# A change to a kernel

A Trainium2 kernel in Tile for eight cores. Each change is traced through the code before it is run; then its result is given, and at the end why.

## The reference

~~~python
import math
import jax
import jax.numpy as jnp
from jax import lax
import numpy as np
D_MODEL = 1024
BATCH = 1
SEQ = 512
DEPTH = 1
PLE_DIM = 256
POOL_WIDTH = D_MODEL // 2
POOL_GROUPS = 4
POOL_GROUP_DIM = POOL_WIDTH // POOL_GROUPS
POOL_WINDOWS = (2, 4, 8, 16)
SB_HEAD_DIM = 64
SB_HEADS = (D_MODEL // 2) // SB_HEAD_DIM
SB_WIDTH = SB_HEADS * SB_HEAD_DIM
Q_BLOCK = 128
N_BRANCHES = 2
OFF_Q = POOL_WIDTH
OFF_K = OFF_Q + SB_WIDTH
OFF_V = OFF_K + SB_WIDTH
OFF_GATE = OFF_V + SB_WIDTH
IN_WIDTH = OFF_GATE + N_BRANCHES * D_MODEL
N_GROUPS = 4
EXPERTS_PER_GROUP = 8
TOP_K_IN_GROUP = 2
D_EXPERT = D_MODEL // 2
LN_EPS = 1e-5
DEEPNORM_ALPHA = (2.0 * DEPTH) ** 0.25
DEEPNORM_BETA = (8.0 * DEPTH) ** -0.25
kernel_name = "hybrid_pool_stickbreak_hmoe_deepnorm"
def layer_norm(x, g, b):
    xf = x.astype(jnp.float32)
    mu = jnp.mean(xf, axis=-1, keepdims=True)
    var = jnp.mean(jnp.square(xf - mu), axis=-1, keepdims=True)
    y = (xf - mu) * lax.rsqrt(var + LN_EPS)
    return (y * g.astype(jnp.float32) + b.astype(jnp.float32)).astype(x.dtype)
def pool_mixer(u, w_pool, pool_scale):
    bsz, seq, _ = u.shape
    uf = u.astype(jnp.float32)
    csum = jnp.pad(jnp.cumsum(uf, axis=1), ((0, 0), (1, 0), (0, 0)))
    pos = jnp.arange(1, seq + 1, dtype=jnp.float32)
    outs = []
    for g, w in enumerate(POOL_WINDOWS):
        sl = slice(g * POOL_GROUP_DIM, (g + 1) * POOL_GROUP_DIM)
        cg = csum[..., sl]
        lo = jnp.pad(cg, ((0, 0), (w - 1, 0), (0, 0)))[:, :seq]
        cnt = jnp.minimum(pos, float(w))[None, :, None]
        outs.append((cg[:, 1:] - lo) / cnt - uf[..., sl])
    pooled = jnp.stack(outs, axis=2).astype(u.dtype)
    mixed = jnp.einsum('bsgc,gcd->bsgd', pooled, w_pool).reshape(bsz, seq, POOL_WIDTH)
    return mixed * pool_scale
def stick_breaking_attention(q, k, v):
    seq = q.shape[2]
    scale = 1.0 / math.sqrt(q.shape[-1])
    outs = []
    for qb in range(seq // Q_BLOCK):
        start = qb * Q_BLOCK
        end = start + Q_BLOCK
        qf = q[:, :, start:end].astype(jnp.float32)
        kf = k[:, :, :end].astype(jnp.float32)
        z = jnp.einsum('bhqd,bhkd->bhqk', qf, kf) * scale
        qpos = jnp.arange(start, end)
        kpos = jnp.arange(end)
        causal = kpos[None, :] < qpos[:, None]
        log_beta = jax.nn.log_sigmoid(z)
        log_rem = jnp.where(causal, jax.nn.log_sigmoid(-z), 0.0)
        later = lax.cumsum(log_rem, axis=3, reverse=True) - log_rem
        a = jnp.where(causal, jnp.exp(log_beta + later), 0.0)
        outs.append(jnp.einsum('bhqk,bhkd->bhqd', a.astype(v.dtype), v[:, :, :end]))
    return jnp.concatenate(outs, axis=2)
def hierarchical_moe(x, w_rg, b_rg, w_re, b_re, w_eg, w_eu, w_ed):
    bsz, seq, d = x.shape
    xt = x.reshape(-1, d)
    xf = xt.astype(jnp.float32)
    group_probs = jax.nn.softmax(xf @ w_rg.astype(jnp.float32) + b_rg.astype(jnp.float32), axis=-1)
    g_idx = jnp.argmax(group_probs, axis=-1)
    g_prob = jnp.take_along_axis(group_probs, g_idx[:, None], axis=1)[:, 0]
    expert_logits = jnp.einsum('td,gde->tge', xf, w_re.astype(jnp.float32)) + b_re.astype(jnp.float32)
    sel_logits = jnp.take_along_axis(expert_logits, g_idx[:, None, None], axis=1)[:, 0]
    top_vals, top_idx = lax.top_k(sel_logits, TOP_K_IN_GROUP)
    top_w = jax.nn.softmax(top_vals, axis=-1) * g_prob[:, None]
    within = jnp.sum(jax.nn.one_hot(top_idx, EXPERTS_PER_GROUP, dtype=jnp.float32) * top_w[..., None], axis=1)
    combine = (jax.nn.one_hot(g_idx, N_GROUPS, dtype=jnp.float32)[:, :, None] * within[:, None, :]).astype(x.dtype)
    y = jnp.zeros_like(xt)
    for g in range(N_GROUPS):
        for e in range(EXPERTS_PER_GROUP):
            h = jax.nn.silu(xt @ w_eg[g, e]) * (xt @ w_eu[g, e])
            y = y + (h @ w_ed[g, e]) * combine[:, g, e, None]
    return y.reshape(bsz, seq, d)
def setup_float32(seed: int = 0) -> dict:
    key = jax.random.key(0)
    ks = jax.random.split(key, 24)
    L, D = DEPTH, D_MODEL
    def nrm(k, shape, scale):
        return jax.random.normal(k, shape, jnp.float32) * scale
    col_scale = jnp.concatenate([
        jnp.ones((POOL_WIDTH + 2 * SB_WIDTH,), jnp.float32),
        jnp.full((SB_WIDTH,), DEEPNORM_BETA, jnp.float32),
        jnp.ones((N_BRANCHES * D,), jnp.float32)])
    return {
        "x": nrm(ks[0], (BATCH, SEQ, D), 1.0),
        "p": nrm(ks[1], (DEPTH, BATCH, SEQ, PLE_DIM), 1.0),
        "w_in": nrm(ks[2], (L, D, IN_WIDTH), D ** -0.5) * col_scale,
        "w_pool": nrm(ks[3], (L, POOL_GROUPS, POOL_GROUP_DIM, POOL_GROUP_DIM), POOL_GROUP_DIM ** -0.5),
        "pool_scale": 1.0 + nrm(ks[4], (L, POOL_WIDTH), 0.1),
        "w_pu": nrm(ks[5], (L, POOL_WIDTH, D), DEEPNORM_BETA * POOL_WIDTH ** -0.5),
        "w_au": nrm(ks[6], (L, SB_WIDTH, D), DEEPNORM_BETA * SB_WIDTH ** -0.5),
        "w_o": nrm(ks[7], (L, D, D), DEEPNORM_BETA * D ** -0.5),
        "ln1_g": 1.0 + nrm(ks[8], (L, D), 0.02),
        "ln1_b": nrm(ks[9], (L, D), 0.02),
        "w_rg": nrm(ks[10], (L, D, N_GROUPS), D ** -0.5),
        "b_rg": nrm(ks[11], (L, N_GROUPS), 0.01),
        "w_re": nrm(ks[12], (L, N_GROUPS, D, EXPERTS_PER_GROUP), D ** -0.5),
        "b_re": nrm(ks[13], (L, N_GROUPS, EXPERTS_PER_GROUP), 0.01),
        "w_eg": nrm(ks[14], (L, N_GROUPS, EXPERTS_PER_GROUP, D, D_EXPERT), DEEPNORM_BETA * D ** -0.5),
        "w_eu": nrm(ks[15], (L, N_GROUPS, EXPERTS_PER_GROUP, D, D_EXPERT), DEEPNORM_BETA * D ** -0.5),
        "w_ed": nrm(ks[16], (L, N_GROUPS, EXPERTS_PER_GROUP, D_EXPERT, D), DEEPNORM_BETA * D_EXPERT ** -0.5),
        "w_pg": nrm(ks[17], (L, D, D), D ** -0.5),
        "w_pp": nrm(ks[18], (L, PLE_DIM, D), DEEPNORM_BETA * PLE_DIM ** -0.5),
        "ln2_g": 1.0 + nrm(ks[19], (L, D), 0.02),
        "ln2_b": nrm(ks[20], (L, D), 0.02),
    }
def reference_float32(x, p, w_in, w_pool, pool_scale, w_pu, w_au, w_o, ln1_g, ln1_b,
              w_rg, b_rg, w_re, b_re, w_eg, w_eu, w_ed, w_pg, w_pp, ln2_g, ln2_b):
    bsz, seq, d = x.shape
    for i in range(DEPTH):
        proj = x @ w_in[i]
        u_pool = proj[..., :OFF_Q]
        q = proj[..., OFF_Q:OFF_K].reshape(bsz, seq, SB_HEADS, SB_HEAD_DIM).transpose(0, 2, 1, 3)
        k = proj[..., OFF_K:OFF_V].reshape(bsz, seq, SB_HEADS, SB_HEAD_DIM).transpose(0, 2, 1, 3)
        v = proj[..., OFF_V:OFF_GATE].reshape(bsz, seq, SB_HEADS, SB_HEAD_DIM).transpose(0, 2, 1, 3)
        gates = jax.nn.sigmoid(proj[..., OFF_GATE:].astype(jnp.float32)).astype(x.dtype)
        gates = gates.reshape(bsz, seq, N_BRANCHES, d)
        pool_out = pool_mixer(u_pool, w_pool[i], pool_scale[i])
        attn_out = stick_breaking_attention(q, k, v).transpose(0, 2, 1, 3).reshape(bsz, seq, SB_WIDTH)
        merged = gates[:, :, 0] * (pool_out @ w_pu[i]) + gates[:, :, 1] * (attn_out @ w_au[i])
        x = layer_norm(DEEPNORM_ALPHA * x + merged @ w_o[i], ln1_g[i], ln1_b[i])
        moe_out = hierarchical_moe(x, w_rg[i], b_rg[i], w_re[i], b_re[i], w_eg[i], w_eu[i], w_ed[i])
        ple = jax.nn.sigmoid(x @ w_pg[i]) * (p[i] @ w_pp[i])
        x = layer_norm(DEEPNORM_ALPHA * x + moe_out + ple, ln2_g[i], ln2_b[i])
    return x
_drawn_inputs = setup_float32
def setup_float32(seed=0):
    import zlib
    import numpy as np
    out = dict(_drawn_inputs(seed))
    spreads = {}
    factors = {'pool_scale': 4.084,
     'ln1_g': 2.983,
     'ln1_b': 2.861,
     'b_rg': 29.469,
     'b_re': 23.484,
     'ln2_g': 8.039,
     'ln2_b': 8.368}
    for name, (base, spread) in spreads.items():
        noise = np.random.default_rng([zlib.crc32(name.encode()), seed]).standard_normal(out[name].shape)
        drawn = base * np.exp(spread * noise) if base else spread * noise
        out[name] = jnp.asarray(drawn.astype(out[name].dtype))
    for name, factor in factors.items():
        out[name] = (out[name] * factor).astype(out[name].dtype)
    return out
def setup_inputs():
    return {k: jnp.asarray(v).astype(jnp.bfloat16) for k, v in setup_float32(0).items()}
def reference(**inputs):
    out = reference_float32(**{k: v.astype(jnp.float32) for k, v in inputs.items()})
    return jax.tree.map(lambda v: v.astype(jnp.bfloat16), out)
~~~

## The kernel

This version passes the check below.

~~~python
import numpy as np
import ml_dtypes
from concourse import mybir
import concourse.bass as bass
ALL = ("core_a", "core_b", "hbm")
BF = mybir.dt.bfloat16
F32 = mybir.dt.float32
U32 = mybir.dt.uint32
A = mybir.AluOpType
F = mybir.ActivationFunctionType
AX = mybir.AxisListType
ds = bass.ds
ALPHA = 2.0 ** 0.25
ALPHA_HI = float(np.float32(ALPHA).astype(ml_dtypes.bfloat16))
ALPHA_LO = ALPHA - ALPHA_HI
EPS = 1e-5
CAP = 64
LIM = CAP
DEPTH = 1 << 20
G8 = [list(range(8))]
def input_shard_spec():
    return {
        "w_pu": (None, None, ALL),
        "w_au": (None, None, ALL),
        "w_eg": (None, None, ALL, None, None),
        "w_eu": (None, None, ALL, None, None),
        "w_ed": (None, None, ALL, None, None),
        "w_pg": (None, None, ALL),
        "w_pp": (None, None, ALL),
    }
def _tables():
    desc = np.tile(np.array([4, 3, 2, 1, 0, 1, 2, 3, 4, 5, 6, 7])[None, :], (128, 1))
    gbase = np.tile(np.tile(np.arange(4) * CAP + 1, 4)[None, :], (128, 1))
    half = np.tile(np.array([-0.5, 0.0, EPS, 0.0])[None, :], (128, 1))
    cf = np.concatenate([desc, gbase, half], axis=1).astype(np.float32)
    bands = []
    for c in range(8):
        w = 2 << (c // 2)
        t = np.arange(512)
        cnt = np.minimum(t + 1, w)
        b = ((t[:, None] > t[None, :] - w) & (t[:, None] <= t[None, :])).astype(np.float64)
        b -= np.diag(cnt)
        b = np.concatenate([b[0:128, 0:128], b[128:256, 128:256], b[0:128, 128:256]], axis=1).astype(ml_dtypes.bfloat16)
        inv = np.tile((1.0 / cnt[:32]).astype(np.float32)[None, :], (128, 1))
        bands.append(np.concatenate([b, inv.view(ml_dtypes.bfloat16)], axis=1))
    return cf, np.stack(bands)
def kernel(tc, ins, outs):
    nc = tc.nc
    out = outs[0]
    cf_np, band_np = _tables()
    cf_d = nc.inline_tensor(cf_np, "ccf")
    band_d = nc.inline_tensor(band_np, "cband")
    x, p = ins["x"], ins["p"]
    w_in = ins["w_in"]
    with tc.sbuf_pool(name="sb", bufs=1) as sb, tc.psum_pool(name="ps", bufs=7) as pp, tc.psum_pool(name="pz", bufs=1) as pz:
        def T(shape, dt, name, tag=None):
            return sb.tile(shape, dt, name=name, tag=tag or name)
        def P(shape=(128, 512), dt=F32):
            return pp.tile(list(shape), dt, name="ps", tag="ps")
        force = {"on": False, "last": None}
        def in_order(i):
            if force["on"]:
                if force["last"] is not None:
                    after(i, force["last"])
                force["last"] = i
            return i
        def mm(*a, **k):
            return in_order(nc.tensor.matmul(*a, **k))
        def transpose(*a):
            return in_order(nc.tensor.transpose(*a))
        flow = []
        ctxs = {}
        def enter(cm):
            cc = cm.__enter__()
            ctxs[id(cc)] = cm
            return cc
        def leave(cc):
            ctxs[id(cc)].__exit__(None, None, None)
        def ld(out, in_, nbytes=1 << 16, depth=DEPTH, **kw):
            d = nc.sync.dma_start(out=out, in_=in_, **kw)
            flow.append((d, nbytes))
            tot = 0
            for e, b in reversed(flow[:-1]):
                tot += b
                if tot >= depth:
                    tc.add_manual_dep(d.ins, e.ins.name, mybir.DependencyInfo(mybir.DependencyClass.Sync, mybir.DependencyReason.DATA), reason="dma depth")
                    break
        def send(cc, k, dst, srcs, **pat):
            tot = 0
            for o, i in srcs:
                tot += cc.remote_dma_broadcast_einops(o, i, remote_sem=cc.sems[k], **pat)
            cc.wait_inc(cc.sems[k], tot, acquire=[dst])
        zt = T([128, 512], BF, "zt")
        nc.vector.memset(zt[:], 0.0)
        def warm(n, rhs=None, lhs=None):
            pd = P()
            lhs = zt[:, 0:128] if lhs is None else lhs
            for _ in range(n):
                mm(pd[0:lhs.shape[-1], :], lhs, zt[:] if rhs is None else rhs, start=True, stop=True)
        def after(late, early):
            tc.add_manual_dep(late.ins, early.ins.name, mybir.DependencyInfo(mybir.DependencyClass.NoSync, mybir.DependencyReason.SCHED_ONLY), reason="order")
        warm(9)
        lnr = T([128, 4, 1024], BF, "lnr", "weg2")
        nc.vector.memset(lnr[:], 0.0)
        xT = T([128, 8, 512], BF, "xT", "r0")
        pida = nc.scalar.partition_id()
        pid = nc.sync.partition_id()
        for h in range(2):
            nc.sync.dma_start_transpose(out=xT[:, 4 * h:4 * h + 4, :], in_=x[0, :, h * 512:(h + 1) * 512])
        w_sb = T([128, 8, 512], BF, "w_sb", "r1")
        def win(c0, n, off, per):
            nc.scalar.dma_start(
                out=w_sb[:, :, c0:c0 + n],
                in_=w_in[0, :, ds(pida * per + off, n)].rearrange("(k p) c -> p k c", p=128),
            )
        win(0, 64, 512, 64)
        win(64, 64, 1024, 64)
        win(128, 64, 0, 64)
        win(192, 64, 1536, 64)
        win(256, 128, 2048, 128)
        win(384, 128, 3072, 128)
        cf = T([128, 32], F32, "cf")
        psc = T([4, 128], BF, "psc")
        wrg = T([128, 2, 16], BF, "wrg")
        rb = T([64, 36], BF, "rb")
        cb = T([128, 512], BF, "cb")
        ident, tri, iota = cb[:, 0:128], cb[:, 128:256], cb[:, 256:512]
        band = T([128, 448], BF, "band")
        ld(band[:], band_d[ds(pid, 1), :, :].rearrange("o p f -> (o p) f"), nbytes=114688)
        inv = band[0:64, 384:448].bitcast(F32)
        wpool = T([128, 4, 128], BF, "wpool")
        ld(wpool[:], ins["w_pool"][0].rearrange("g (p b) d -> (g p) b d", b=4), nbytes=131072)
        w_pu = T([128, 4, 128], BF, "w_pu")
        ld(w_pu[:], ins["w_pu"][0].rearrange("(g p) d -> p g d", p=128), nbytes=262144)
        w_au = T([128, 4, 128], BF, "w_au")
        ld(w_au[:], ins["w_au"][0].rearrange("(p b) d -> p b d", b=4), nbytes=131072)
        desc4, iota8 = cf[0:64, 0:4], cf[0:64, 4:12]
        gbase, mhalf, epsv = cf[:, 12:28], cf[:, 28:29], cf[:, 29:31]
        xo = T([128, 512], BF, "xo")
        for h in range(2):
            ld(xo[h * 64:(h + 1) * 64, :], x[0, ds(pid * 64, 64), h * 512:(h + 1) * 512])
        w_o = T([128, 8, 1024], BF, "w_o", "big1")
        small = [(lnr[0:1, j, :], ins[nm][0:1, :]) for j, nm in enumerate(("ln1_g", "ln1_b", "ln2_g", "ln2_b"))]
        small += [
            (cf[:], cf_d[:, :]),
            (wrg[:], ins["w_rg"][0].rearrange("(h q k) g -> q h (k g)", q=128, k=4)),
            (rb[:, 0:4], ins["b_rg"][0:1, :].to_broadcast([64, 4])),
            (rb[:, 4:36], ins["b_re"][0:1, :, :].rearrange("o g e -> o (g e)").to_broadcast([64, 32])),
        ]
        ld(psc[:], ins["pool_scale"][0, :].rearrange("(g p) -> g p", p=128), nbytes=1 << 12)
        for j in range(8):
            ld(w_o[:, j, :], ins["w_o"][0, 128 * j:128 * j + 128], nbytes=1 << 18)
            for o, i in small[j:j + 1] if j < 7 else small[7:]:
                ld(o, i, nbytes=1 << 12, allow_slow_non_contiguous=True)
        w_pg = T([128, 8, 128], BF, "w_pg")
        ld(w_pg[:], ins["w_pg"][0].rearrange("(p k) c -> p k c", k=8), nbytes=1 << 18)
        w_pp = T([128, 2, 128], BF, "w_pp")
        p4 = T([128, 4, 256], BF, "p4")
        wre = T([128, 2, 4, 32], BF, "wre")
        small = [(wre[:, h], ins["w_re"][0, :, h * 512:(h + 1) * 512, :].rearrange("g (q k) e -> q g (k e)", k=4)) for h in range(2)]
        small += [(w_pp[:], ins["w_pp"][0].rearrange("(p k) c -> p k c", k=2))]
        small += [(p4[:, b, :], p[0, 0].rearrange("(r b a) f -> r b a f", b=4, a=16)[:, b]) for b in range(4)]
        weg, weu, wed = [], [], []
        gu3 = T([128, 2, 8, 512], BF, "gu3", "big1")
        for g in range(4):
            a = T([128, 8, 512], BF, f"weg{g}") if g < 3 else gu3[:, 0]
            b = T([128, 8, 512], BF, f"weu{g}") if g < 3 else gu3[:, 1]
            d = T([128, 4, 1024], BF, f"wed{g}")
            weg.append(a)
            weu.append(b)
            wed.append(d)
        for g in range(4):
            for src, dst in (("w_eg", weg[g]), ("w_eu", weu[g])):
                n = 2
                for j in range(0, 8, n):
                    ld(dst[:, j:j + n, :], ins[src][0, g, 0, 128 * j:128 * (j + n)].rearrange("(k p) f -> p k f", p=128), nbytes=n << 17)
                    if small:
                        ld(*small.pop(0), allow_slow_non_contiguous=True)
        for q in range(2):
            for n in range(4):
                for g in (2 * q, 2 * q + 1):
                    ld(wed[g][:, :, n * 256:(n + 1) * 256], ins["w_ed"][0, g, 0, :, n * 256:(n + 1) * 256].rearrange("(k p) d -> p k d", p=128), nbytes=1 << 18)
        ones = T([128, 128], BF, "ones")
        nc.gpsimd.memset(cb[:, 0:256], 0.0)
        nc.gpsimd.affine_select(out=ident, in_=ident, pattern=[[-1, 128]], compare_op=A.not_equal, fill=1.0, base=0, channel_multiplier=1)
        nc.gpsimd.affine_select(out=tri, in_=tri, pattern=[[-1, 128]], compare_op=A.is_ge, fill=1.0, base=0, channel_multiplier=1)
        nc.gpsimd.iota(out=iota, pattern=[[1, 256]], base=1, channel_multiplier=0, allow_small_or_imprecise_dtypes=True)
        nc.gpsimd.memset(ones[:], 1.0)
        mask = T([128, 512], BF, "mask")
        nc.gpsimd.memset(mask[:], 0.0)
        nc.gpsimd.affine_select(out=mask[:, 384:512], in_=mask[:, 384:512], pattern=[[-1, 128]], compare_op=A.is_gt, fill=1.0, base=0, channel_multiplier=1)
        Pt = []
        for i in range(4):
            n = 128 * (i + 1)
            t = T([128, n + 1], F32, f"Pt{i}")
            nc.gpsimd.memset(t[:, n:n + 1], 1.0)
            Pt.append(t)
        idh = T([128, 128], BF, "idh")
        idl = T([128, 128], BF, "idl")
        idf = T([128, 128], BF, "idf")
        ident32 = T([128, 128], F32, "ident32")
        pairm = T([128, 2, 64], F32, "pairm")
        nc.gpsimd.tensor_copy(out=ident32[:], in_=ident)
        nc.gpsimd.tensor_scalar(out=idh[:], in0=ident32[:], scalar1=ALPHA_HI, scalar2=None, op0=A.mult)
        nc.gpsimd.tensor_scalar(out=idl[:], in0=ident32[:], scalar1=ALPHA_LO, scalar2=None, op0=A.mult)
        nc.gpsimd.tensor_scalar(out=idf[:], in0=ident32[:], scalar1=0.5, scalar2=None, op0=A.mult)
        nc.gpsimd.tensor_tensor(out=pairm[:, 0, :], in0=ident32[:, 0:64], in1=ident32[:, 64:128], op=A.add)
        nc.gpsimd.tensor_scalar(out=pairm[:, 0, :], in0=pairm[:, 0, :], scalar1=0.5, scalar2=None, op0=A.mult)
        nc.gpsimd.tensor_copy(out=pairm[:, 1, :], in_=pairm[:, 0, :])
        pairmv = pairm[:].rearrange("p a b -> p (a b)")
        pr = T([128, 4, 512], BF, "pr", "xa")
        nc.gpsimd.tensor_copy(out=pr[0:1, 0, 1:2], in_=xT[0:1, 7, 0:1])
        pqk = P()
        force["on"] = True
        for k in range(8):
            mm(pqk[:], w_sb[:, k, 0:128], xT[:, k, :], start=k == 0, stop=k == 7)
            if k == 3:
                warm(5, xT[:, 0, :])
        qT = T([64, 512], BF, "qT")
        kT = T([64, 512], BF, "kT")
        nc.vector.tensor_copy(out=qT[:], in_=pqk[0:64, :])
        nc.scalar.copy(out=kT[:], in_=pqk[64:128, :])
        puv = P((128, 4, 128))
        uv = T([128, 4, 128], BF, "uv")
        def uv_mm(i):
            for k in range(8):
                mm(puv[:, i, :], xT[:, k, i * 128:(i + 1) * 128], w_sb[:, k, 128:256], start=k == 0, stop=k == 7)
        ar3 = T([128, 4, 256], BF, "ar3")
        ar1 = T([128, 4, 256], BF, "ar1")
        t0r = T([128, 8, 64], BF, "t0r")
        t1r = T([128, 8, 64], BF, "t1r")
        c1 = enter(tc.collective(replica_groups=G8, shared_outs=[pr[:], ar3[:], ar1[:], t0r[:], t1r[:]], sems=5))
        pair = dict(repeat="R (a b) t -> S (R a) b t", sizes={"a": 16, "b": 4})
        ats = {}
        sgs = {}
        def zs(i):
            n = 128 * (i + 1)
            z = P()
            mm(z[:, 0:n], qT[:, i * 128:(i + 1) * 128], kT[:, 0:n], start=True, stop=True)
            sgs[i] = T([128, n], F32, f"sg{i}")
            nc.scalar.activation(out=sgs[i][:], in_=z[:, 0:n], func=F.Sigmoid, scale=-0.125)
        def stick(i):
            n = 128 * (i + 1)
            sc = nc.vector.tensor_tensor_scan(
                out=Pt[i][:, 0:n][:, ::-1], data0=sgs[i][:, ::-1], data1=mask[:, 512 - n:512][:, ::-1], initial=1.0, op0=A.mult, op1=A.max)
            a = T([128, n], BF, f"a{i}")
            nc.vector.tensor_tensor(out=a[:], in0=Pt[i][:, 1:n + 1], in1=Pt[i][:, 0:n], op=A.subtract)
            ats[i] = a
            return sc
        uv_mm(0)
        uv_mm(1)
        nc.vector.tensor_copy(out=uv[:, 0:2, :], in_=puv[:, 0:2, :])
        zs(3)
        stick(3)
        uv_mm(2)
        uv_mm(3)
        nc.scalar.copy(out=uv[:, 2:4, :], in_=puv[:, 2:4, :])
        zs(2)
        zs(1)
        zs(0)
        ppl = P((64, 4, 128))
        for t in range(4):
            mm(ppl[:, t, :], uv[:, t, 0:64], band[:, 0:128] if t == 0 else band[:, 128:256], start=True, stop=t == 0)
            if t:
                mm(ppl[:, t, :], uv[:, t - 1, 0:64], band[:, 256:384], start=False, stop=True)
        stick(2)
        ps_ = T([64, 512], BF, "ps_")
        pplf = ppl[:].rearrange("p a t -> p (a t)")
        tt32 = nc.vector.tensor_tensor(out=ps_[:, 0:32], in0=pplf[:, 0:32], in1=inv, op=A.mult)
        after(stick(1), tt32)
        stick(0)
        nc.scalar.activation(out=ps_[:, 32:512], in_=pplf[:, 32:512], func=F.Copy, scale=inv[:, 31:32])
        send(c1, 0, pr[:], [(pr[:], ps_[:])], **pair)
        G = [T([128, 512], F32, f"G{j}") for j in range(2)]
        pgs = [P(), P()]
        def gate_mm(j, lo, hi):
            for k in range(lo, hi):
                mm(pgs[j][:], w_sb[:, k, 256 + j * 128:384 + j * 128], xT[:, k, :], start=k == 0, stop=k == 7)
        ars = []
        pav = P((64, 512))
        att = {}
        def tr(i):
            pt = P((128, 4, 128), BF)
            for j in range(i + 1):
                transpose(pt[:, j, :], ats[i][:, j * 128:(j + 1) * 128], ident)
            att[i] = T([128, i + 1, 128], BF, f"at{i}")
            nc.scalar.copy(out=att[i][:], in_=pt[:, 0:i + 1, :])
        def av(i):
            for j in range(i + 1):
                mm(pav[:, i * 128:(i + 1) * 128], uv[:, j, 64:128], att[i][:, j, :], start=j == 0, stop=j == i, skip_group_check=True)
            if i % 2 == 0:
                lo = 128 * i
                As = T([64, 256], BF, f"As{i}")
                nc.vector.tensor_copy(out=As[:], in_=pav[:, lo:lo + 256])
                ar = ar3 if i else ar1
                send(c1, 1 if i else 2, ar[:], [(ar[:], As[:])], **pair)
                ars.append((lo, ar))
        gate_mm(0, 0, 8)
        nc.scalar.activation(out=G[0][:], in_=pgs[0][:], func=F.Sigmoid)
        tr(3)
        ppc = P((128, 4), BF)
        transpose(ppc[:], psc[:], cb[0:4, 0:4])
        psct = T([128, 4], BF, "psct")
        nc.scalar.copy(out=psct[:], in_=ppc[:])
        w_ps = T([128, 4, 128], BF, "w_ps")
        nc.gpsimd.tensor_tensor(out=w_ps[:], in0=w_pu[:], in1=psct[:].unsqueeze(2).to_broadcast([128, 4, 128]), op=A.mult)
        pwt = P((128, 4, 128), BF)
        for b in range(4):
            transpose(pwt[:, b, :], wpool[:, b, :], ident)
        wpT = T([128, 4, 128], BF, "wpT")
        nc.scalar.copy(out=wpT[:], in_=pwt[:])
        gate_mm(1, 0, 2)
        av(3)
        tr(2)
        gate_mm(1, 2, 4)
        av(2)
        tr(1)
        tr(0)
        gate_mm(1, 4, 8)
        nc.scalar.activation(out=G[1][:], in_=pgs[1][:], func=F.Sigmoid)
        av(1)
        av(0)
        pwm = P((128, 4, 128))
        for b in range(4):
            for g in range(4):
                mm(pwm[32 * g:32 * g + 32, b, :], wpT[:, b, 32 * g:32 * g + 32], w_ps[:, g, :], start=True, stop=True, skip_group_check=True)
        wmix = T([128, 4, 128], BF, "wmix")
        nc.scalar.copy(out=wmix[:], in_=pwm[:])
        force["on"] = False
        pP = P()
        for b in range(4):
            mm(pP[:], wmix[:, b, :], pr[:, b, :], start=b == 0, stop=b == 3)
        t0 = T([128, 512], BF, "t0")
        nc.vector.tensor_tensor(out=t0[:], in0=pP[:], in1=G[0][:], op=A.mult)
        send(c1, 3, t0r[:], [(t0r[:], t0[:].rearrange("p (s t) -> p s t", s=8))], rearrange="R p S t -> S p R t")
        t1 = T([128, 512], BF, "t1")
        for lo, ar in ars:
            pA = P((128, 256))
            for r in range(4):
                mm(pA[:], w_au[:, r, :], ar[:, r, :], start=r == 0, stop=r == 3)
            t1_i = nc.vector.tensor_tensor(out=t1[:, lo:lo + 256], in0=pA[:], in1=G[1][:, lo:lo + 256], op=A.mult)
        send(c1, 4, t1r[:], [(t1r[:], t1[:].rearrange("p (s t) -> p s t", s=8))], rearrange="R p S t -> S p R t")
        leave(c1)
        pX = pz.tile([128, 512], F32, name="pz", tag="pz")
        after(mm(pX[:], idh[:], xo[:], start=True, stop=False, skip_group_check=True), force["last"])
        mm(pX[:], idl[:], xo[:], start=False, stop=False, skip_group_check=True)
        lnp = T([128, 4, 512], BF, "lnp")
        for j in range(4):
            pb = P()
            for h in range(2):
                mm(pb[h * 64:(h + 1) * 64, :], ones[:, 0:64], lnr[:, j, h * 512:(h + 1) * 512], start=True, stop=True, skip_group_check=True)
            nc.scalar.copy(out=lnp[:, j, :], in_=pb[:])
        for ti, tr in enumerate((t0r, t1r)):
            for k in range(8):
                for h in range(2):
                    mm(pX[h * 64:(h + 1) * 64, :], tr[:, k, :], w_o[:, k, h * 512:(h + 1) * 512], start=False, stop=ti == 1 and k == 7, skip_group_check=True)
        def layer_norm(src, gi, nm, outs_, mid=None, after=None, warm_n=0):
            st = T([128, len(outs_), 6], F32, "st" + nm) if gi else T([128, 1, 6], F32, "st" + nm)
            mv = T([128, 2], F32, "mv" + nm)
            w = 512 // st.shape[1]
            for c in range(st.shape[1]):
                nc.vector.bn_stats(out=st[:, c, :], in_=src[:, c * w:c * w + w])
            nc.vector.bn_aggr(out=mv[:], in_=st[:])
            nc.vector.scalar_tensor_tensor(out=mv[:, 1:2], in0=mv[:, 0:1], scalar=mv[:, 0:1], in1=mv[:, 1:2], op0=A.mult, op1=A.add)
            pm = P((128, 2))
            if warm_n:
                warm(warm_n, t1r[:].rearrange("p s t -> p (s t)"))
            mm(pm[:], pairmv, mv[:], start=True, stop=True)
            ms = T([128, 2], F32, "ms" + nm)
            nc.vector.tensor_tensor(out=ms[:], in0=pm[:], in1=epsv, op=A.add)
            va = T([128, 1], F32, "va" + nm)
            nc.vector.scalar_tensor_tensor(out=va[:], in0=ms[:, 0:1], scalar=ms[:, 0:1], in1=ms[:, 1:2], op0=A.mult, op1=A.subtract, reverse1=True)
            if mid:
                mid()
            rs = T([128, 1], F32, "rs" + nm)
            nc.gpsimd.tensor_tensor(out=rs[:], in0=va[:], in1=mhalf, op=A.pow)
            xg = T([128, 512], F32, "xg" + nm, "G0")
            nc.vector.scalar_tensor_tensor(out=xg[:], in0=src[:], scalar=ms[:, 0:1], in1=lnp[:, gi, :], op0=A.subtract, op1=A.mult)
            if after:
                after(xg, rs)
            for o, c0, n in outs_:
                nc.vector.scalar_tensor_tensor(out=o[:], in0=xg[:, c0:c0 + n], scalar=rs[:], in1=lnp[:, gi + 1, c0:c0 + n], op0=A.mult, op1=A.add)
        x1b = T([128, 512], BF, "x1b")
        x1f = T([128, 512], F32, "x1f")
        hold = {}
        wrf = T([128, 2, 4, 36], F32, "wrf")
        wrf_i = nc.vector.tensor_copy(out=wrf[:, :, :, 0:4], in_=wrg[:].rearrange("q h (k g) -> q h k g", g=4))
        after(wrf_i, t1_i)
        for h in range(2):
            wrf_i = nc.vector.tensor_copy(
                out=wrf[:, h, :, 4:36].rearrange("q k (g e) -> q k g e", e=8),
                in_=wre[:, h].rearrange("q g (k e) -> q k g e", e=8))
            after(wrf_i, t1_i)
        def logits(xt):
            pl = P((64, 36))
            for k in range(4):
                for h in range(2):
                    hold["lg"] = mm(pl[:], xt[:, k, h * 64:(h + 1) * 64], wrf[:, h, k, :], start=(k == 0 and h == 0), stop=(k == 3 and h == 1))
            return pl
        pbt = P((128, 4, 128), BF)
        for k in range(4):
            transpose(pbt[:, k, :], lnp[:, 1, k:512:4], ident)
        bt = T([128, 4, 128], F32, "bt", "G1")
        nc.scalar.copy(out=bt[:], in_=pbt[:])
        brow = T([64, 36], F32, "brow")
        def router_bias():
            pbr = logits(bt)
            nc.vector.tensor_tensor(out=brow[:], in0=pbr[:], in1=rb[:], op=A.add)
        def route(xg, rs):
            hold["rs"] = rs
            ptx = P((128, 4, 128))
            for k in range(4):
                transpose(ptx[:, k, :], xg[:, k:512:4], ident32[:])
            xgb = bt[:].rearrange("p a b -> p (a b)").bitcast(BF)[:, 0:512]
            x1t = T([128, 4, 128], F32, "x1t")
            nc.scalar.copy(out=x1t[:], in_=ptx[:])
            warm(2, xgb)
            hold["pl"] = logits(x1t)
            warm(6, xgb)
        layer_norm(pX, 0, "1", [(x1b, 0, 512), (x1f, 0, 512)], mid=router_bias, after=route, warm_n=5)
        x1lo = T([128, 512], BF, "x1lo", "kT")
        nc.gpsimd.tensor_tensor(out=x1lo[:], in0=x1f[:], in1=x1b[:], op=A.subtract)
        xall = T([128, 4, 1024], BF, "xall", "r1")
        cw = T([128, 4, 4], F32, "cw")
        plr = T([64, 8, 128], BF, "plr")
        cnts = T([1, 8, 16], F32, "cnts")
        c2 = enter(tc.collective(replica_groups=G8, shared_outs=[xall[:], cw[:], plr[:], cnts[:]], sems=4))
        send(
            c2, 0, xall[:], [(xall[:, :, h * 512:(h + 1) * 512], x1b[h * 64:(h + 1) * 64, :]) for h in range(2)],
            repeat="R (b a) f -> S (R a) b f", sizes={"a": 16, "b": 4})
        lg = T([64, 36], F32, "lg")
        nc.vector.scalar_tensor_tensor(out=lg[:], in0=hold["pl"][:], scalar=hold["rs"][0:64, :], in1=brow[:], op0=A.mult, op1=A.add)
        rsc = T([64, 16], F32, "rsc")
        gmx, ngm, gs_, m4, e10, den, w1 = [rsc[:, i:i + 1] for i in range(7)]
        oh4 = T([64, 4], F32, "oh4")
        sc4 = T([64, 4], F32, "sc4")
        sel = T([64, 8], F32, "sel")
        tmp = T([64, 4, 8], F32, "tmp")
        ge = T([64, 4], F32, "ge")
        v8 = T([64, 8], F32, "v8")
        i8 = T([64, 8], U32, "i8")
        if8 = T([64, 2], F32, "if8")
        oa = T([64, 8], F32, "oa")
        ob = T([64, 8], F32, "ob")
        nc.vector.tensor_reduce(out=gmx, in_=lg[:, 0:4], axis=AX.X, op=A.max)
        nc.gpsimd.tensor_scalar(out=ngm, in0=gmx, scalar1=-1.0, scalar2=None, op0=A.mult)
        nc.scalar.activation(out=ge[:], in_=lg[:, 0:4], func=F.Exp, bias=ngm, accum_out=gs_)
        nc.vector.scalar_tensor_tensor(out=sc4[:], in0=lg[:, 0:4], scalar=gmx, in1=desc4, op0=A.is_equal, op1=A.mult)
        nc.vector.tensor_reduce(out=m4, in_=sc4[:], axis=AX.X, op=A.max)
        nc.vector.tensor_scalar(out=oh4[:], in0=sc4[:], scalar1=m4, scalar2=None, op0=A.is_equal)
        nc.vector.tensor_tensor(out=tmp[:], in0=lg[:, 4:36].rearrange("p (g e) -> p g e", g=4), in1=oh4[:].unsqueeze(2).to_broadcast([64, 4, 8]), op=A.mult)
        nc.vector.tensor_reduce(out=sel[:], in_=tmp[:].rearrange("p g e -> p e g"), axis=AX.X, op=A.add)
        nc.vector.max(out=v8[:], in_=sel[:])
        nc.scalar.activation(out=e10, in_=v8[:, 0:1], func=F.Exp, scale=-1.0, bias=v8[:, 1:2])
        nc.vector.max_index(out=i8[:], in_max=v8[:], in_values=sel[:])
        nc.vector.tensor_copy(out=if8[:], in_=i8[:, 0:2])
        nc.vector.tensor_scalar(out=oa[:], in0=iota8, scalar1=if8[:, 0:1], scalar2=None, op0=A.is_equal)
        nc.vector.tensor_scalar(out=ob[:], in0=iota8, scalar1=if8[:, 1:2], scalar2=None, op0=A.is_equal)
        nc.vector.scalar_tensor_tensor(out=den, in0=e10, scalar=1.0, in1=gs_, op0=A.add, op1=A.mult)
        nc.vector.scalar_tensor_tensor(out=ob[:], in0=ob[:], scalar=e10, in1=oa[:], op0=A.mult, op1=A.add)
        nc.vector.reciprocal(out=w1, in_=den)
        cs = T([64, 8, 4], F32, "cs")
        nc.vector.tensor_tensor(out=cs[:], in0=ob[:].unsqueeze(2).to_broadcast([64, 8, 4]), in1=oh4[:].unsqueeze(1).to_broadcast([64, 8, 4]), op=A.mult)
        cs_i = nc.vector.tensor_scalar(out=cs[:], in0=cs[:], scalar1=w1, scalar2=None, op0=A.mult)
        send(c2, 1, cw[:], [(cw[:], cs[:])], rearrange="R (b a) S g -> S (R a) b g", sizes={"a": 16, "b": 4})
        pTv = T([128, 2, 4, 128], BF, "pTv")
        ptp = P((128, 2, 4, 128), BF)
        for k in range(2):
            for b in range(4):
                transpose(ptp[:, k, b, :], p4[:, b, k:256:2], ident)
        after(nc.vector.tensor_copy(out=pTv[:], in_=ptp[:]), cs_i)
        pZ = pz.tile([128, 512], F32, name="pz", tag="pz")
        after(mm(pZ[:], idh[:], x1b[:], start=True, stop=False, skip_group_check=True), hold["lg"])
        mm(pZ[:], idl[:], x1b[:], start=False, stop=False, skip_group_check=True)
        mm(pZ[:], idh[:], x1lo[:], start=False, stop=False, skip_group_check=True)
        x1T = T([128, 8, 4, 128], BF, "x1T", "r0")
        for b in range(4):
            px = P((128, 8, 128), BF)
            for k in range(8):
                transpose(px[:, k, :], xall[:, b, k:1024:8], ident)
            for k in range(0, 8, 4):
                nc.scalar.copy(out=x1T[:, k:k + 4, b, :], in_=px[:, k:k + 4, :])
        pgt = P((128, 4, 128))
        ppp = P((128, 4, 128))
        def ple_mm(b, dep=None):
            for k in range(8):
                m = mm(pgt[:, b, :], x1T[:, k, b, :], w_pg[:, k, :], start=k == 0, stop=k == 7)
                if dep is not None:
                    after(m, dep)
            for k in range(2):
                mm(ppp[:, b, :], pTv[:, k, b], w_pp[:, k, :], start=k == 0, stop=k == 1)
        ple_mm(0)
        ple_mm(1)
        mk = T([128, 4, 4], BF, "mk")
        nc.vector.tensor_scalar(out=mk[:], in0=cw[:], scalar1=0.0, scalar2=None, op0=A.is_gt)
        ppf = P((128, 16))
        mkf = mk[:].rearrange("p b g -> p (b g)")
        mm(ppf[:], tri, mkf, start=True, stop=False, skip_group_check=True)
        for i in range(1, 4):
            ppf_i = mm(ppf[:, 4 * i:16], ones[:], mkf[:, 0:16 - 4 * i], start=False, stop=i == 3, skip_group_check=True)
        def dispatch(pos, valid):
            ok = T([128, 16], F32, "ok")
            nc.vector.scalar_tensor_tensor(out=ok[:], in0=pos, scalar=float(LIM), in1=valid, op0=A.is_lt, op1=A.mult)
            sl = T([128, 16], F32, "sl")
            nc.vector.tensor_tensor(out=sl[:], in0=pos, in1=gbase, op=A.add)
            nc.vector.tensor_tensor(out=sl[:], in0=sl[:], in1=ok[:], op=A.mult)
            slot = T([128, 4], F32, "slot")
            nc.vector.tensor_reduce(out=slot[:], in_=sl[:].rearrange("p (b g) -> p b g", g=4), axis=AX.X, op=A.add)
            S = T([128, 4, 256], BF, "S")
            for b in range(4):
                hold["S"] = nc.vector.tensor_scalar(out=S[:, b, :], in0=iota, scalar1=slot[:, b:b + 1], scalar2=None, op0=A.is_equal)
            return S
        def gather(S):
            xg = T([128, 8, 256], BF, "xgat")
            for kk in range(4):
                pg = P((128, 2, 256))
                for k2 in range(2):
                    k = kk * 2 + k2
                    for b in range(4):
                        mm(pg[:, k2, :], xall[:, b, k * 128:(k + 1) * 128], S[:, b, :], start=b == 0, stop=b == 3)
                if kk % 2:
                    nc.scalar.copy(out=xg[:, 2 * kk:2 * kk + 2, :], in_=pg[:])
                else:
                    nc.vector.tensor_copy(out=xg[:, 2 * kk:2 * kk + 2, :], in_=pg[:])
            return xg
        def scatter_tables(S):
            pws = P((128, 2, 2))
            for q in range(2):
                for b in range(4):
                    mm(pws[:, q, :], S[:, b, q * 128:(q + 1) * 128], whl[:, b, :], start=b == 0, stop=b == 3)
            ws = T([128, 2], F32, "ws")
            nc.vector.tensor_reduce(out=ws[:], in_=pws[:], axis=AX.X, op=A.add)
            pst = P((128, 2, 4, 128), BF)
            for q in range(2):
                for b in range(4):
                    transpose(pst[:, q, b, :], S[:, b, q * 128:(q + 1) * 128], ident)
            ST = T([128, 2, 4, 128], BF, "ST")
            nc.vector.tensor_copy(out=ST[:], in_=pst[:])
            return ws, ST
        def experts(xg, ws, done):
            ys = T([128, 2, 1024], BF, "ys", "ar3")
            hts = []
            for g in range(4):
                ph = P((128, 2, 4, 64))
                for w, W in enumerate((weg[g], weu[g])):
                    for m in range(4):
                        for k in range(8):
                            mm(ph[:, w, m, :], W[:, k, m * 128:(m + 1) * 128], xg[:, k, g * 64:(g + 1) * 64], start=k == 0, stop=k == 7)
                sg = T([128, 4, 64], F32, f"sil{g}", ("sg1", "sg2", "sg3", "Pt3")[g])
                nc.scalar.activation(out=sg[:], in_=ph[:, 0], func=F.Silu)
                ht = T([128, 4, 64], BF, f"ht{g}")
                hts.append(ht)
                nc.vector.tensor_tensor(out=ht[:], in0=sg[:], in1=ph[:, 1], op=A.mult)
            for q in range(2):
                w = 256 if q else 512
                for c in range(0, 1024, w):
                    py = P((128, w))
                    for m in range(4):
                        for e in range(2):
                            mm(py[e * 64:(e + 1) * 64, :], hts[2 * q + e][:, m, :], wed[2 * q + e][:, m, c:c + w], start=m == 0, stop=m == 3)
                    nc.scalar.activation(out=ys[:, q, c:c + w], in_=py[:], func=F.Copy, scale=ws[:, q:q + 1])
                    if q:
                        done(c // 256, ys)
            return ys
        ple_mm(2, ppf_i)
        ple_mm(3, ppf_i)
        warm(2, xall[:, 0, 0:512], mkf)
        S = dispatch(ppf[:], mkf)
        s_last = hold["S"]
        wt = T([128, 4], F32, "wt")
        nc.vector.tensor_reduce(out=wt[:], in_=cw[:], axis=AX.X, op=A.add)
        whl = T([128, 4, 2], BF, "whl")
        nc.vector.tensor_copy(out=whl[:, :, 0], in_=wt[:])
        nc.vector.tensor_tensor(out=whl[:, :, 1], in0=wt[:], in1=whl[:, :, 0], op=A.subtract)
        xg = gather(S)
        ws, ST = scatter_tables(S)
        pcur = T([128, 16], F32, "pcur")
        nc.vector.tensor_copy(out=pcur[:], in_=ppf[:])
        pcn = P((1, 4))
        for b in range(4):
            mm(pcn[:], ones[:, 0:1], mkf[:, 4 * b:4 * b + 4], start=b == 0, stop=b == 3)
        cnt = T([1, 16], F32, "cnt")
        nc.vector.tensor_reduce(out=cnt[:], in_=pcn[:].unsqueeze(1).to_broadcast([1, 16, 4]), axis=AX.X, op=A.max)
        send(c2, 3, cnts[:], [(cnts[:], cnt[:])], repeat="R p c -> S p R c")
        th = T([128, 4, 128], F32, "th", "ar1")
        nc.scalar.activation(out=th[:], in_=pgt[:], func=F.Tanh, scale=0.5)
        ple = T([128, 4, 128], BF, "ple")
        ple_i = nc.vector.scalar_tensor_tensor(out=ple[:], in0=th[:], scalar=1.0, in1=ppp[:], op0=A.add, op1=A.mult)
        after(ple_i, s_last)
        send(c2, 2, plr[:], [(plr[:], ple[:])], rearrange="R (S a) b c -> S (b a) R c", sizes={"a": 16, "b": 4})
        leave(c2)
        for h in range(2):
            mm(pZ[h * 64:(h + 1) * 64, :], idf[0:64, 0:64], plr[:, 4 * h:4 * h + 4, :].rearrange("p r c -> p (r c)"), start=False, stop=False, skip_group_check=True)
        yb = T([128, 4, 1024], BF, "yb", "xa")
        yr = T([128, 8, 512], BF, "yr", "r0")
        O = [T([128, 8, 256], BF, f"O{j}", ("O0", "ar1")[j]) for j in range(2)]
        def scatter(ST, ys, c, add):
            for b in range(4):
                po = P((128, 256))
                for q in range(2):
                    mm(po[:], ST[:, q, b, :], ys[:, q, c:c + 256], start=q == 0, stop=q == 1)
                o = yb[:, b, c:c + 256]
                if add:
                    nc.vector.tensor_tensor(out=o, in0=po[:], in1=o, op=A.add)
                elif b % 2:
                    nc.scalar.copy(out=o, in_=po[:])
                else:
                    nc.vector.tensor_copy(out=o, in_=po[:])
        def open_sum():
            return enter(tc.collective(replica_groups=G8, shared_outs=[yr[:], O[0][:], O[1][:]], sems=6))
        def send_sum(cc, j):
            hs, c = slice(j // 2 * 64, j // 2 * 64 + 64), j % 2 * 256
            dst = yr[hs, :, c:c + 256]
            send(cc, j, dst, [(dst, yb[:, :, j * 256:(j + 1) * 256])], rearrange="R (S a) b f -> S (b a) R f", sizes={"a": 16, "b": 4})
        def finish(cc, nm):
            for j in range(4):
                n, c = j // 2, j % 2 * 256
                hs = slice(n * 64, (n + 1) * 64)
                if j == 2:
                    warm(3, yb[:, 3, 512:1024])
                for r in range(8):
                    mm(pZ[hs, c:c + 256], ident[hs, hs], yr[hs, r, c:c + 256], start=False, stop=r == 7, skip_group_check=True)
            ob2 = [T([128, 256], BF, f"ob2{j}") for j in range(2)]
            layer_norm(pZ, 2, nm, [(ob2[0], 0, 256), (ob2[1], 256, 256)])
            for j in range(2):
                send(cc, 4 + j, O[j][:], [(O[j][:], ob2[j][:])], repeat="R p f -> S p R f")
            leave(cc)
            for j in range(2):
                for h, eng in ((0, nc.sync), (1, nc.scalar)):
                    c0 = h * 512 + j * 256
                    eng.dma_start(
                        out=out[0, :, c0:c0 + 256].rearrange("(r t) f -> t r f", t=64),
                        in_=O[j][h * 64:(h + 1) * 64, :, :])
        c3 = open_sum()
        def piece(j, ys):
            scatter(ST, ys, j * 256, False)
            send_sum(c3, j)
        experts(xg, ws, piece)
        mosti = T([1, 1], mybir.dt.int32, "mosti")
        nc.vector.tensor_reduce(out=mosti[:], in_=cnts[:].rearrange("p r c -> p (r c)"), axis=AX.X, op=A.max)
        most = nc.values_load(mosti[0:1, 0:1], min_val=0, max_val=512)
        finish(c3, "2")
        with tc.If(most > LIM):
            nc.vector.memset(yb[:], 0.0)
            with tc.For_i(0, (most - 1) // LIM):
                nc.vector.tensor_scalar(out=pcur[:], in0=pcur[:], scalar1=-float(LIM), scalar2=None, op0=A.add)
                valid = T([128, 16], F32, "valid")
                nc.vector.scalar_tensor_tensor(out=valid[:], in0=pcur[:], scalar=0.0, in1=mkf, op0=A.is_ge, op1=A.mult)
                S2 = dispatch(pcur[:], valid[:])
                xg2 = gather(S2)
                ws2, ST2 = scatter_tables(S2)
                experts(xg2, ws2, lambda j, ys: scatter(ST2, ys, j * 256, True))
            c4 = open_sum()
            for j in range(4):
                send_sum(c4, j)
            finish(c4, "3")
~~~

## The check

Each version is built for the chip and then run in the instruction-level simulator with its race detector on. The run must end, and the outputs must be finite and agree with the reference within bounds. A version can fail by a data race, a semaphore race, a deadlock, NaN or inf, wrong values, a read of memory that it has not written, or a refusal by the build. The simulator fills memory that was never written with NaN and refuses most reads of bytes that still belong to an earlier tile. Tile gives a tile its slot at its first write; tiles of one tag take their slots in the order in which the code first writes them, while other ready work may be reordered; a deadlock over slots is found when the kernel is built. The race detector takes semaphore waits and drains, with what follows from them, as order. Queue order serves between TensorE's matmuls and transposes, except in the row-tile case below; on another engine it does not order a compute instruction's write after an earlier compute instruction's read, whatever the distance. It also counts as data races, when nothing orders them, two engines on one PSUM bank and 32-partition quadrant, reads included; two matmuls from different row tiles of one tiling mode into one bank and quadrant; and two Pool instructions in which different Q7 cores both read or both write the same 16 partitions, the cores being counted from each operand's start partition. A wait on an engine's compute instruction covers its earlier compute instructions. Most reads of SBUF or PSUM bytes last written under another tensor's name are refused, padding included.

## Change 1, to the kernel above

~~~diff
--- before.py
+++ after.py
@@ -537,7 +537,7 @@
             ST = T([128, 2, 4, 128], BF, "ST")
             nc.vector.tensor_copy(out=ST[:], in_=pst[:])
             return ws, ST
-        def experts(xg, ws, done):
+        def experts(xg, ws, pre, post):
             ys = T([128, 2, 1024], BF, "ys", "ar3")
             hts = []
             for g in range(4):
@@ -553,14 +553,18 @@
                 nc.vector.tensor_tensor(out=ht[:], in0=sg[:], in1=ph[:, 1], op=A.mult)
             for q in range(2):
                 w = 256 if q else 512
+                for j in range(3 if q else 0):
+                    pre(j, ys)
                 for c in range(0, 1024, w):
                     py = P((128, w))
                     for m in range(4):
                         for e in range(2):
                             mm(py[e * 64:(e + 1) * 64, :], hts[2 * q + e][:, m, :], wed[2 * q + e][:, m, c:c + w], start=m == 0, stop=m == 3)
                     nc.scalar.activation(out=ys[:, q, c:c + w], in_=py[:], func=F.Copy, scale=ws[:, q:q + 1])
+                    if q and c == 256:
+                        pre(3, ys)
                     if q:
-                        done(c // 256, ys)
+                        post(c // 256, ys)
             return ys
         ple_mm(2, ppf_i)
         ple_mm(3, ppf_i)
@@ -594,18 +598,21 @@
         yb = T([128, 4, 1024], BF, "yb", "xa")
         yr = T([128, 8, 512], BF, "yr", "r0")
         O = [T([128, 8, 256], BF, f"O{j}", ("O0", "ar1")[j]) for j in range(2)]
-        def scatter(ST, ys, c, add):
+        pos = {}
+        def scatter(ST, ys, j, q):
+            if q == 0:
+                pos[j] = [P((128, 2, 256)) for _ in range(2)]
             for b in range(4):
-                po = P((128, 256))
-                for q in range(2):
-                    mm(po[:], ST[:, q, b, :], ys[:, q, c:c + 256], start=q == 0, stop=q == 1)
-                o = yb[:, b, c:c + 256]
+                mm(pos[j][b // 2][:, b % 2, :], ST[:, q, b, :], ys[:, q, j * 256:(j + 1) * 256], start=q == 0 and b % 2 == 0, stop=q == 1, skip_group_check=True)
+        def collect(j, add):
+            for h in range(2):
+                o = yb[:, 2 * h:2 * h + 2, j * 256:(j + 1) * 256]
                 if add:
-                    nc.vector.tensor_tensor(out=o, in0=po[:], in1=o, op=A.add)
-                elif b % 2:
-                    nc.scalar.copy(out=o, in_=po[:])
+                    nc.vector.tensor_tensor(out=o, in0=pos[j][h][:], in1=o, op=A.add)
+                elif h and j == 3:
+                    nc.scalar.copy(out=o, in_=pos[j][h][:])
                 else:
-                    nc.vector.tensor_copy(out=o, in_=po[:])
+                    nc.vector.tensor_copy(out=o, in_=pos[j][h][:])
         def open_sum():
             return enter(tc.collective(replica_groups=G8, shared_outs=[yr[:], O[0][:], O[1][:]], sems=6))
         def send_sum(cc, j):
@@ -632,10 +639,11 @@
                         out=out[0, :, c0:c0 + 256].rearrange("(r t) f -> t r f", t=64),
                         in_=O[j][h * 64:(h + 1) * 64, :, :])
         c3 = open_sum()
-        def piece(j, ys):
-            scatter(ST, ys, j * 256, False)
+        def post(j, ys):
+            scatter(ST, ys, j, 1)
+            collect(j, False)
             send_sum(c3, j)
-        experts(xg, ws, piece)
+        experts(xg, ws, lambda j, ys: scatter(ST, ys, j, 0), post)
         mosti = T([1, 1], mybir.dt.int32, "mosti")
         nc.vector.tensor_reduce(out=mosti[:], in_=cnts[:].rearrange("p r c -> p (r c)"), axis=AX.X, op=A.max)
         most = nc.values_load(mosti[0:1, 0:1], min_val=0, max_val=512)
@@ -649,7 +657,10 @@
                 S2 = dispatch(pcur[:], valid[:])
                 xg2 = gather(S2)
                 ws2, ST2 = scatter_tables(S2)
-                experts(xg2, ws2, lambda j, ys: scatter(ST2, ys, j * 256, True))
+                def post2(j, ys):
+                    scatter(ST2, ys, j, 1)
+                    collect(j, True)
+                experts(xg2, ws2, lambda j, ys: scatter(ST2, ys, j, 0), post2)
             c4 = open_sum()
             for j in range(4):
                 send_sum(c4, j)
~~~

### Trace

1. Hunks in order.
- `experts` takes `pre, post` in place of `done`.
- In the q loop, `pre(0..2)` runs before the q=1 pieces, `pre(3)` runs after the ACT write at c=256, and `post(c // 256)` replaces `done`. `ys` and the PSUM tag "ps" (7 banks) are touched.
- `scatter(ST, ys, j, q)` keeps two [128,2,256] F32 tiles per j in the new dict `pos`. The q=0 call makes them and the q=1 call adds to them.
- `collect(j, add)` moves two banks into `yb`, with ACT only for j=3, h=1.
- `piece` becomes `post`. The loop gets `post2` and its own `pre` lambda.
- No SBUF tile, semaphore or DMA is added.

2. Names. `pos = {}` is a kernel-level dict. `dispatch(pos, valid)` has a parameter of that name, which shadows it only inside `dispatch`. `scatter` and `collect` use the dict, which is defined before `experts(xg, ws, ...)` is called. `pre` and `post` are parameters inside `experts`. The outer lambda hands over the outer `ST`, and the loop's lambda hands over `ST2`, assigned two lines above. No caller still passes `c` or uses `done`: the only two `experts` calls are both rewritten.

3. Indices of the q=0 half. `pre(0..2)` reads `ys[:, 0, j*256:(j+1)*256]`, columns 0..767, and `pre(3)` reads 768..1023. In the q=0 trip w=512, so c=0 and c=512 have written all of `ys[:, 0, 0:1024]` through the ACT activation before any `pre`. For the q=1 half, trip c=0 writes `ys[:, 1, 0:256]` and `post(0)` reads exactly that. At c=256, `pre(3)` reads only q=0 data and `post(1)` reads 256..511. At c=768, `post(3)` reads 768..1023, and `pos[3]` has existed since c=256. No read comes before its write.

4. Is each tile one bank? 2*256*4 = 2048 bytes, exactly one. Each matmul writes 256 columns at offset 0 or 1024 bytes, so none crosses a bank.

5. Slots. Before `experts`, are older "ps" tiles free? `ppf` ends with `pcur`, `pcn` with `cnt`, `pgt` with `th` and `ppp` with `ple`. None of those readers needs anything from `experts`. The four `ph` end with Silu and the `ht` multiply, and the two q=0 `py` tiles end with their activations.
First writes in q=1 then run: pos[0] (2 tiles), pos[1] (2), pos[2] (2), py0: seven banks, all in use. py1 needs one bank. py0 is released by its activation, which depends only on work already issued, so py1 can take that bank. pos[3] needs two more. pos[0] is released by `collect(0)`, whose q=1 matmuls need `ys[:,1,0:256]` from py0, and these stand in the code before py1. So two banks come free without any later instruction.
At c=512, py2 takes the bank of py1; at c=768, py3 takes that of py2, or one left by pos[1] or pos[2]. In the tightest place six `pos` banks plus one `py` make 7 of 7.

6. Would a fixed rotation close a cycle? py1 would take pos[0][0]'s bank, pos[3][0] that of pos[0][1], and pos[3][1] that of pos[1][0]. The last is freed only by `post(1)`, which stands after `pre(3)` in code. That would be a wait backwards if rotation and strict queue order both held. But slots come from a pool of free slots, so pos[3][1] may take pos[0]'s second bank: py0's bank serves py1, and pos[0]'s two serve pos[3]. Even if py1 took a pos[0] bank, py0's would then be free for pos[3]. No cycle is found.

7. Accumulation flags. For tile h=0: q=0, b=0 has `start=q == 0 and b % 2 == 0` true; b=1 has it false; q=1, b=0 and b=1 are both false. By the Trainium skill's PSUM page, the starting matmul clears the written-bits of the whole 2 KiB bank on the quadrants it writes. The output covers 128 partitions, so all four are cleared. b=0 then sets bits for columns 0..255. b=1 finds columns 256..511 clear and overwrites, so stale bytes of the bank's earlier tile are not added. At q=1 all bits are set and both halves add. For b=2, 3 the other tile repeats this. This is the page's idiom of one start for two groups on disjoint columns of a bank.
Two starts would have broken it: the second would clear b=0's bits, and the q=1 product would replace the q=0 sum. The `b % 2 == 0` term prevents that.

8. Can b=1 be put before b=0? Their columns are disjoint, and such an exchange would let b=0's start wipe b=1's bits. Both are on TensorE and have the same inputs ready at once (`ST` whole, the same `ys` slice). Dependencies in PSUM are kept by bank, with two TensorE instructions of one tensor left in queue order, and the tile's slot is also given at b=0's write. MATMULs start and complete in program order, so b=0 lands first. While these groups are open, pieces of other j use other banks and cannot clear these bits.

9. Row tiles and bank conflicts. The `ST` operands span 128 rows, so K=128 is one full row tile. `py` also has K=128 and goes to its own bank. The pZ matmuls on 64 rows use the separate pz bank. In `collect` each reader covers a whole tile, so it follows all four matmuls of that bank. The ACT copy for j=3 reads `pos[3][1]` while DVE reads `pos[3][0]`; those are different banks.

10. Operand legality. `pos[j][h][:]` is [128,2,256] F32, and `o = yb[:, 2*h:2*h+2, ...]` is [128,2,256] BF. `tensor_copy`, `scalar.copy` and `tensor_tensor` each have one PSUM input, the add's other input being SBUF `yb`. Blocks b=2h and 2h+1 map to `[:, b % 2]` of tile `b // 2`, which agrees with `yb`'s index. `skip_group_check=True` covers the interleaved open groups.

11. `send_sum(c3, j)` reads `yb[:, :, j*256:(j+1)*256]` after both `collect` halves, so all four b are written. Order and counts of sends are unchanged: j = 0, 1, 2, 3 on semaphores 0..3.

12. The overflow loop. `nc.vector.memset(yb[:], 0.0)` precedes it, and `collect(j, True)` adds into `yb`. The body makes its pos tiles once, each trip writes them with a fresh start, and the last ones are released by `collect(3, True)` inside the body. `pos` is overwritten at trace time by j keys, with no reader left from the first call. The sum over q formed in PSUM is the same as before, rounded to BF once.

13. Weighing. No fault was met. The riskiest new access is the b=1 matmul without start into columns that no matmul of this tile has written. It is closed by `start=q == 0 and b % 2 == 0` on b=0, which clears the whole bank first, with TensorE order behind it. The second risk is the full use of seven banks at py0, closed by `collect(0, ...)` standing before pos[3]'s first write. The forecast is that the version passes.

Verdict before the run: it passes the check (chance of passing: 85 in 100).

### Result

The version passed the check.

## Why change 1 passed

A near version gave wrong values:

~~~text
AssertionError: relative error 1.093776e-01 > 2e-2
assert 0.10937762490451551 < 0.02
~~~

From that version to this one:

~~~diff
--- before.py
+++ after.py
@@ -604,5 +604,5 @@
                 pos[j] = [P((128, 2, 256)) for _ in range(2)]
             for b in range(4):
-                mm(pos[j][b // 2][:, b % 2, :], ST[:, q, b, :], ys[:, q, j * 256:(j + 1) * 256], start=q == 0, stop=q == 1, skip_group_check=True)
+                mm(pos[j][b // 2][:, b % 2, :], ST[:, q, b, :], ys[:, q, j * 256:(j + 1) * 256], start=q == 0 and b % 2 == 0, stop=q == 1, skip_group_check=True)
         def collect(j, add):
             for h in range(2):
@@ -610,5 +610,5 @@
                 if add:
                     nc.vector.tensor_tensor(out=o, in0=pos[j][h][:], in1=o, op=A.add)
-                elif h:
+                elif h and j == 3:
                     nc.scalar.copy(out=o, in_=pos[j][h][:])
                 else:
~~~

Each `pos[j][h]` tile is `P((128, 2, 256))`: 2*256*4 = 2048 bytes, one whole PSUM bank shared by two accumulation groups, b even in columns 0..255 and b odd in 256..511. Both stay open from the q=0 call until the q=1 call, so this is where the sum could most easily break.

The deciding rule is on the Trainium skill's PSUM page: a matmul with the start flag clears the written-bits, not the data, of the whole bank over the quadrants it writes. With `start=q == 0 and b % 2 == 0` only the first matmul of each bank starts. The odd block finds clear bits and overwrites; at q=1 every bit is set and both halves add. TensorE's program order keeps the even block first.

The near version has `start=q == 0`. There the odd block's start clears the even block's bits, so the even block's q=1 matmul overwrites its q=0 partial sum. Blocks 0 and 2 would lose the products of each core's experts of groups 0 and 1, the q=0 half. The values stay finite, which fits `relative error 1.093776e-01 > 2e-2`. The other differing line, `elif h:`, only moves copies of whole banks from VectorE to ScalarE and cannot change a sum that way.

On a chip. No chip run of this version is shown, and a pass in the simulator leaves that open.

The trace in hindsight. Step 7 decided it, and named the near version's fault beforehand: the second start "would clear b=0's bits, and the q=1 product would replace the q=0 sum". Step 8 closes the order of the two blocks.

Recounted: 2048 bytes per tile; six `pos` banks plus one `py` make 7 of 7. One detail is false: step 2 says `ST2` is "assigned two lines above" the loop's lambda, but with `post2` between them it is assigned four lines above. The point, that `ST2` is assigned before it is used, stands.

Step 6 leaned on "slots come from a pool of free slots"; the completed build settles that no slot deadlock arises. In step 8, that dependencies are kept by bank rests on the builder's behaviour, and the passing values agree with it. Whether the run entered the `most > LIM` loop of step 12 is not shown by the result.

To carry over. When two accumulation groups are put in one PSUM bank on the same quadrants and stay open together, check that only the first matmul issued there, on each quadrant, carries the start flag and that the groups use disjoint columns.
